# A change to a kernel

A Trainium2 kernel in raw Bass. Each change is traced through the code before it is run; then its result is given, and at the end why.

## The inputs

From the reference program:

~~~python
D_MODEL = 2048
BATCH = 1
SEQ = 512
DEPTH = 1
DEC_BATCH = 8
DEC_SEQ = 4
PAST_LEN = 2048
PAGE_SIZE = 128
D_MIX = D_MODEL
N_GROUPS = 4
D_GROUP = D_MIX // N_GROUPS
HEAD_DIM = 64
N_HEADS_FOX = D_GROUP // HEAD_DIM
N_HEADS_SB = D_GROUP // HEAD_DIM
POOL_WINDOWS = (2, 4, 8, 16)
POOL_MAX = max(POOL_WINDOWS)
POOL_CH = D_GROUP // len(POOL_WINDOWS)
CONV_W = 4
LRU_BLOCKS = 8
LRU_BLOCK_DIM = D_GROUP // LRU_BLOCKS
LRU_C = 8.0
D_FF = 4 * D_MODEL
D_IN = 9 * D_GROUP + N_HEADS_FOX
QBLOCK = 128
FORGET_BIAS = 2.0
EPS = 1e-6
kernel_name = 'hybrid_pool_rglru_fox_stickbreak_step'
~~~

The reference program's inputs, by name, type and shape:

~~~text
x_prompt: float32 [1, 512, 2048]
x_sample: float32 [8, 4, 2048]
cache_fox_kv: float32 [1, 160, 128, 2, 8, 64]
cache_fox_logf: float32 [1, 160, 128, 8]
cache_sb_kv: float32 [1, 160, 128, 2, 8, 64]
state_pool: float32 [1, 8, 15, 512]
state_conv: float32 [1, 8, 3, 512]
state_lru: float32 [1, 8, 512]
page_table: int32 [8, 16]
norm1_g: float32 [1, 2048]
w_in: float32 [1, 2048, 4616]
pool_w: float32 [1, 4, 128, 128]
pool_scale: float32 [1, 512]
conv_w: float32 [1, 4, 512]
conv_b: float32 [1, 512]
lru_wa: float32 [1, 8, 64, 64]
lru_ba: float32 [1, 512]
lru_wx: float32 [1, 8, 64, 64]
lru_bx: float32 [1, 512]
lru_lambda: float32 [1, 512]
fox_bf: float32 [1, 8]
fox_q_g: float32 [1, 64]
fox_k_g: float32 [1, 64]
out_g: float32 [1, 2048]
w_out: float32 [1, 2048, 2048]
norm2_g: float32 [1, 2048]
w_up: float32 [1, 2048, 8192]
w_down: float32 [1, 8192, 2048]
~~~

## The kernel

This version passes the check below. Parts that the changes do not touch are left out, as marked.

~~~python
from contextlib import ExitStack
import numpy as np
import concourse.bass as bass
from concourse import mybir
F32 = mybir.dt.float32
F32R = mybir.dt.float32r
I32 = mybir.dt.int32
ALU = mybir.AluOpType
ACT = mybir.ActivationFunctionType
AX_X = mybir.AxisListType.X
P = 128
D_MODEL, D_GROUP, D_FF = 2048, 512, 8192
SEQ, DEC_BATCH, DEC_SEQ = 512, 8, 4
# ... lines 14 to 19 stand in the diff
HEADS, HEAD_DIM = 8, 64
PAIRS = HEADS // 2
KEYS = PAST + NEW
KT = D_MODEL // P
GT = D_GROUP // P
ROWS = 32
POOL_MAX, CONV_W = 16, 4
LRU_C = 8.0
EPS = 1e-6
MASKED = -1.0e30
CHUNK = 2048
IN_GROUPS, OUT_GROUPS, FF_CHUNKS = 9, 4, 16
C_IN = 1
C_OUT = C_IN + 4 * IN_GROUPS
C_MLP = C_OUT + 4 * OUT_GROUPS
CHUNKS = C_MLP + 8 * FF_CHUNKS
U_POOL, X_LRU, G_LRU, FQ, FK, FV, SQ, SK, SV = range(9)
# ... lines 37 to 58 left out
def build_step(nc, xT, weights, params, consts, dconsts, neg_head, pool_w, lru_w, state_pool,
# ... lines 60 to 62 left out
    BASE = 16512
    A_CONST = BASE
    A_RAW = A_CONST + 8192 + 4096 + 2176
    A_PROJ = A_RAW + 6 * CHUNK * 4
    SLOT = GT * TOK * 4
    A_ACT = A_PROJ + IN_GROUPS * SLOT
    A_END = 229344
    A_KEEP = A_END - 19200
    def at(name, shape, dt, offset):
        return nc.alloc_sbuf_tensor_at(name, shape, dt, offset=offset)
    class Region:
        def __init__(self, start, end):
            self.next, self.end = start, end
        def take(self, name, shape, dt=F32):
            size = int(np.prod(shape[1:])) * 4
            t = at(name, shape, dt, self.next)
            self.next += (size + 31) // 32 * 32
            assert self.next <= self.end, (name, self.next, self.end)
            return t
# ... lines 82 to 84 left out
    logit = r.take("logit", [HEADS, TOK])
# ... lines 86 to 90 left out
    top = r.take("top", [1, P])
    r = Region(A_RAW, A_PROJ)
    w_raw = [r.take(f"w_raw{i}", [P, CHUNK]) for i in range(2)]
# ... lines 94 to 101 stand in the diff
    r = Region(A_ACT, A_KEEP)
    lx = r.take("lx", [P, GT, TOK])
    lr = r.take("lr", [P, GT, TOK])
    li = r.take("li", [P, GT, TOK])
    la = r.take("la", [P, GT, TOK])
    lm = r.take("lm", [P, GT, TOK])
    ext_conv = r.take("ext_conv", [P, GT, DEC_BATCH, CONV_W - 1 + DEC_SEQ])
    seq_a = r.take("seq_a", [P, GT, DEC_BATCH, DEC_SEQ + 1])
    seq_u = r.take("seq_u", [P, GT, DEC_BATCH, DEC_SEQ + 1])
    h0 = r.take("h0", [P, GT, DEC_BATCH])
    last_h = r.take("last_h", [P, GT])
# ... lines 113 to 142 left out
    r = Region(A_PROJ + SV * SLOT, A_PROJ + (SV + 1) * SLOT)
# ... lines 144 to 146 left out
    o_own = r.take("o_own", [P, D_GROUP])
    neg_head_sb = at("neg_head_sb", [HEADS, HEADS * P], F32, A_CONST + 8192)
    d_r = at("d_r", [P, PAGE * 4 + NEW], F32, A_CONST + 8192 + 4096)
# ... lines 150 to 164 stand in the diff
    def dc(name, a=0, n=1):
        return dconst[:, DCONST[name] + a:DCONST[name] + a + n]
    def pcol(name, k=0):
        return par[:, PARAM[name] + k:PARAM[name] + k + 1]
    minus_one = const[0:1, N_CONST - 1:N_CONST]
    def sem(name):
        return ctx.enter_context(nc.semaphore(name))
    consts_in = sem("consts_in")
    x_loaded = [sem(f"x_loaded{i}") for i in range(4)]
    w_loaded = [sem(f"w_loaded{i}") for i in range(2)]
# ... lines 175 to 182 stand in the diff
    rstd = sem("rstd")
    normed = sem("normed")
    a_high = sem("a_high")
    a_low = sem("a_low")
# ... lines 187 to 254 left out
    d_pt = sem("d_pt")
    d_ptsb = sem("d_ptsb")
    d_av = sem("d_av")
# ... lines 258 to 266 stand in the diff
    hid_l = sem("hid_l")
    n_outs = [0]
    class Own:
        def __init__(self, eng, s):
            self.eng, self.s, self.n = eng, s, 0
        def then(self, ins):
            ins.then_inc(self.s, 1)
            self.n += 1
            return self.n
        def wait(self, n=None):
            self.eng.wait_ge(self.s, self.n if n is None else n)
    ENGINES = 5
    def end_stage(eng, n):
        eng.sem_inc(stage_end, 1)
        eng.wait_ge(stage_end, ENGINES * n)
    def load_chunk(sp, c0, i=0, step=0):
        if not (c0 < 2 and step == 0):
            sp.wait_ge(w_low, c0 - 1 + step * i)
        sp.dma_start(w_raw[c0 % 2][:], weights[bass.ds(c0 + step * i, 1)].rearrange("a p n -> (a p) n")
                     ).then_inc(w_loaded[c0 % 2], 16)
    def high_part(act, c0, i=0, step=0):
        act.wait_ge(w_loaded[c0 % 2], 16 * (c0 // 2 + 1) + 8 * step * i)
        if not (c0 < 2 and step == 0):
            act.wait_ge(strips, 4 * (c0 - 1) + 4 * step * i)
        nc.scalar.activation(w_hi[c0 % 2][:], w_raw[c0 % 2][:], ACT.Copy).then_inc(w_high, 1)
    def low_part(dve, c0, i=0, step=0):
# ... lines 293 to 324 stand in the diff
            ready(act, t)
            if t >= t0 + 2:
                act.wait_ge(summed, k - 1)
            elif t0 > 0:
                act.wait_ge(a_low, k - 1)
            nc.scalar.activation(tmp[t % 2][:], src(t), ACT.Square).then_inc(squares, 1)
    def norm_act(act, own, src, jobs, tmp, k0, j0, ready, between=None, squared=False):
# ... lines 332 to 351 stand in the diff
            if t == t0:
                nc.vector.tensor_copy(tmp[2][:], tmp[t % 2][:]).then_inc(summed, 1)
            else:
                dve.wait_ge(summed, k0 + t)
                nc.vector.tensor_tensor(tmp[2][:], tmp[2][:], tmp[t % 2][:], ALU.add).then_inc(summed, 1)
    def norm_dve(dve, src, gain, jobs, tmp, k0, j0, between=None, summed_up=False):
        for j, (t0, n) in enumerate(jobs):
            if not summed_up:
# ... lines 360 to 373 stand in the diff
                nc.vector.scalar_tensor_tensor(out=tmp[t % 2][:], in0=src(t), scalar=gain(t), in1=tmp[3][:],
                                               op0=ALU.mult, op1=ALU.mult).then_inc(normed, 1)
                if t > t0:
                    low(t - 1)
            low(t0 + n - 1)
            dve.wait_ge(a_low, k0 + t0 + n)
    def norm_pe(pe, jobs, tmp, k0, j0):
        for j, (t0, n) in enumerate(jobs):
            pe.wait_ge(summed, k0 + t0 + n)
# ... lines 383 to 389 stand in the diff
    NORMY = [(GT * g, GT) for g in range(4)]
    NORM2 = [(0, KT)]
    y_slot = [Y_POOL, Y_LRU, Y_FOX, Y_SB]
    def y_src(t):
        return proj[:, y_slot[t // GT], t % GT]
    T_OUT = 1 + 4 * IN_GROUPS
    T_MLP = T_OUT + 4 * OUT_GROUPS
    T_LAST = T_MLP + 20 * FF_CHUNKS - 16
    UNITS = 4 * HEADS
    block = ctx.enter_context(nc.Block())
    @block.sync
    def _(sp):
        sp.dma_start(par[:], params).then_inc(consts_in, 16)
        sp.dma_start(const[:], consts).then_inc(consts_in, 16)
        for q in range(4):
# ... lines 405 to 414 stand in the diff
        sp.dma_start(neg_head_sb[:], neg_head).then_inc(signs_in, 16)
        sp.dma_start(pool_w_sb[:], pool_w).then_inc(small_in, 16)
        sp.dma_start(lru_w_sb[:], lru_w).then_inc(small_in, 16)
# ... lines 418 to 420 left out
        sp.dma_start(pool_p, proj[:, U_POOL, :, SEQ - POOL_MAX + 1:SEQ]).then_inc(src_out, 16)
        sp.dma_start(conv_p, proj[:, X_LRU, :, SEQ - CONV_W + 1:SEQ]).then_inc(src_out, 16)
        sp.dma_start(kv_out[3], proj[:, SV]).then_inc(kv_stored, 16)
        sp.dma_start(kv_out[2], proj[:, SK]).then_inc(kv_stored, 16)
        sp.dma_start(kv_out[1], proj[:, FV]).then_inc(kv_stored, 16)
        sp.wait_ge(table_in, 16)
        def load_keys(b, x, cache, first):
            for j in range(4):
                for c in range(4):
# ... lines 430 to 432 left out
                    sp.dma_start(k_ring[:, j, c].rearrange("p h k -> p (h k)"),
                                 cache[bass.ds(page, 1)].rearrange("a p n -> (a p) n")).then_inc(k_loaded[j], 16)
# ... lines 435 to 445 left out
        sp.dma_start(kv_out[0], proj[:, FK]).then_inc(outs, 16)
        sp.wait_ge(new_lf, 1)
        sp.dma_start(logf_out, logit[:]).then_inc(outs, 16)
        n_outs[0] += 2
        sp.wait_ge(lf_rows, 1)
        for b in range(DEC_BATCH):
            r0 = ROWS * (b % 4) + ROWS - HEADS
            k0 = 4 * PAGE + DEC_SEQ * b
            sp.dma_start(decay[r0:r0 + HEADS, b // 4, k0:k0 + DEC_SEQ],
                         logit[:, SEQ + DEC_SEQ * b:SEQ + DEC_SEQ * b + DEC_SEQ]).then_inc(decay_in, 16)
        load_keys(0, 1, sb_k, False)
        with sp.Fori(1, DEC_BATCH) as b:
            load_keys(b, 0, fox_k, False)
            load_keys(b, 1, sb_k, False)
# ... lines 460 to 477 stand in the diff
    @block.gpsimd
    def _(pool):
        own = Own(pool, pool_own)
# ... lines 481 to 486 left out
        nc.gpsimd.tensor_copy(ext_pool[:, :, :, PRE:],
                              proj[:, U_POOL, :, SEQ:].rearrange("p g (b t) -> p g b t", b=DEC_BATCH)
                              ).then_inc(ext_ready, 1)
        for g in range(GT):
# ... lines 491 to 501 left out
            for level in range(g + 1):
# ... lines 503 to 506 left out
                lo = 2 * back - 1
# ... lines 508 to 518 left out
            nc.gpsimd.tensor_tensor(d[:], d[:], u, ALU.subtract).then_inc(pool_diff, 1)
# ... lines 520 to 525 left out
        for j in range(8):
            nc.gpsimd.indirect_dma_start(decay[:, j // 4, PAGE * (j % 4):PAGE * (j % 4) + PAGE], None, logf_cache,
                                         bass.IndirectOffsetOnAxis(ap=idx[:, j:j + 1], axis=0)).then_inc(lf_gather, 16)
        pool.wait_ge(lf_gather, 16 * 9)
        pool.sem_inc(lf_rows, 1)
        pool.wait_ge(pool_diff, GT)
# ... lines 532 to 535 left out
        pool.sem_inc(q_cleared, 1)
        def load_values(b, x, cache, first):
            for c in range(4):
                for j in range(4):
# ... lines 540 to 542 left out
                    pool.dma_start(v_ring[:, c, j], cache[bass.ds(page, 1)].rearrange("a p n -> (a p) n")
# ... lines 544 to 547 left out
        with pool.Fori(1, DEC_BATCH) as b:
            load_values(b, 0, fox_v, False)
            load_values(b, 1, sb_v, False)
        end_stage(pool, 3)
    @block.scalar
    def _(act):
# ... lines 554 to 579 stand in the diff
        own.then(f(e1, lam, ACT.Abs))
        own.wait()
        own.then(f(e1, e1, ACT.Exp, scale=-1.0))
        own.wait()
        f(e1, e1, ACT.Ln, bias=1.0).then_inc(lam_ln, 1)
        act.wait_ge(vecs_ready, 1)
        for n in range(8):
            g, dst = n % 4, (lr, li)[n // 4]
            act.wait_ge(gate_mm, n + 1)
            f(dst[:, g].rearrange("p (h t) -> p h t", h=2), pair_of(n), ACT.Exp, scale=-1.0,
              bias=derived[:, n:n + 1]).then_inc(gate_read, 1)
        act.wait_ge(gates_sig, 1)
        for g in range(GT):
            f(la[:, g], lr[:, g], ACT.Exp, scale=derived[:, 8 + g:9 + g]).then_inc(decay_act, 1)
        for g in range(GT):
            f(lm[:, g], lr[:, g], ACT.Tanh, scale=derived[:, 12 + g:13 + g]).then_inc(decay_act, 1)
# ... lines 596 to 598 left out
        f(li[:], proj[:, G_LRU], ACT.Square).then_inc(gelu_in, 1)
        act.wait_ge(gelu_arg, 2)
        f(li[:], li[:], ACT.Tanh, scale=0.7978845608028654).then_inc(gelu_tanh, 1)
        act.wait_ge(src_out, 32)
        for g in range(GT):
            act.wait_ge(gate_mm, 8 + g + 1)
            f(proj[:, Y_POOL, g].rearrange("p (h t) -> p h t", h=2), pair_of(g), ACT.Copy,
              scale=pcol("pool_scale", g)).then_inc(gate_read, 1)
# ... lines 607 to 612 left out
        own.then(f(lf_e, lf_e, ACT.Exp, scale=-1.0))
        own.wait()
        f(lf_e, lf_e, ACT.Ln, bias=1.0).then_inc(lf_ln, 1)
        act.wait_ge(new_lf, 1)
        def v_store(n):
            act.wait_ge(v_turned, n + 1)
            x, tt = divmod(n, 5)
            if tt < 4:
                f(v_tok[x][:, tt], bank[:, 4 + n % 4], ACT.Copy).then_inc(v_stored, 1)
            else:
                f(v_new[x][:], bank[0:NEW, 4 + n % 4], ACT.Copy).then_inc(v_stored, 1)
        for t in range(8):
            src = proj[:, (FQ, FK)[t // 4], t % 4]
            if t >= 2:
                act.wait_ge(head_sum, t - 1)
            f(sq_tmp[t % 2][:], src, ACT.Square).then_inc(head_sq, 1)
# ... lines 629 to 632 left out
            rs = rs_tmp[t % 2][:].rearrange("p (h t) -> p h t", h=2)
            own.then(f(rs, bank[:, 2 * (t % 2):2 * (t % 2) + 2, 0:HALF], ACT.Ln, scale=1.0 / HEAD_DIM, bias=EPS))
            own.wait()
            f(rs, rs, ACT.Exp, scale=-0.5).then_inc(head_rs, 1)
# ... lines 637 to 639 left out
        def prompt_logs(i):
# ... lines 641 to 647 left out
            f(a, a, ACT.Ln, bias=1.0).then_inc(s_ln, 1)
# ... lines 649 to 655 left out
        def prompt_turned(k):
# ... lines 657 to 660 left out
            f(pts[:, 0:n], bank[:, 2, 0:n], ACT.Copy).then_inc(s_ptsb, 1)
# ... lines 662 to 680 left out
        def seq_logs(u):
# ... lines 682 to 687 left out
            f(d_l[:], d_l[:], ACT.Ln, bias=1.0).then_inc(d_ln, 1)
# ... lines 689 to 691 left out
        def seq_turned(u):
# ... lines 693 to 696 left out
            f(pt_new[:], bank[0:NEW, 7, NEW:NEW + P], ACT.Copy).then_inc(d_ptsb, 1)
        def seq_weight(u):
            act.wait_ge(d_shift, u + 1)
            if u % 2 == 0:
                f(dstat[:, 8:9], bank[:, 6, 200:201], ACT.Exp, bias=dstat[:, 3:4]).then_inc(d_weight, 1)
            else:
                f(dstat[:, 8:9], bank[:, 6, 200:201], ACT.Exp, scale=-1.0).then_inc(d_weight, 1)
        for i in range(UNITS + 1):
# ... lines 705 to 720 left out
                    seq_weights(u)
                prompt_weights(i)
            if i >= 1:
# ... lines 724 to 798 stand in the diff
        v.tensor_copy(ext_conv[:, :, :, PRE:], proj[:, X_LRU, :, SEQ:].rearrange("p g (b t) -> p g b t", b=DEC_BATCH)
                      ).then_inc(ext_ready, 1)
        own.then(v.tensor_scalar(derived[:, 0:8], par[:, PARAM["ba"]:PARAM["ba"] + 8], -1.0, None, ALU.mult))
        own.then(v.tensor_scalar(derived[:, 20:21], pcol("fox_q"), HEAD_DIM ** -0.5, None, ALU.mult))
        own.then(v.tensor_scalar(derived[:, 8:12], par[:, PARAM["lam"]:PARAM["lam"] + 4], -1.0, 0.0, ALU.mult, ALU.max))
        own.wait()
        dve.wait_ge(lam_ln, 1)
        own.then(v.tensor_tensor(derived[:, 8:12], derived[:, 8:12], derived[:, 16:20], ALU.add))
        own.wait()
        own.then(v.tensor_scalar(derived[:, 12:16], derived[:, 8:12], LRU_C, None, ALU.mult))
        own.wait()
        v.tensor_scalar(derived[:, 8:12], derived[:, 8:12], -LRU_C, None, ALU.mult).then_inc(vecs_ready, 1)
# ... lines 811 to 831 left out
        for e in (lr, li):
            own.then(v.tensor_scalar(e[:], e[:], 1.0, None, ALU.add))
            own.wait()
            ins = v.reciprocal(e[:], e[:])
            if e is lr:
                own.then(ins)
        ins.then_inc(gates_sig, 1)
        dve.wait_ge(gates_sig, 1)
        dve.wait_ge(conv_ready, 2 * GT)
# ... lines 841 to 850 left out
        v.tensor_tensor(lm[:], lm[:], li[:], ALU.mult).then_inc(gelu_arg, 1)
# ... lines 852 to 860 left out
        def row(t):
# ... lines 862 to 873 left out
        own.then(v.scalar_tensor_tensor(out=li[:], in0=li[:], scalar=1.0, in1=gate, op0=ALU.add, op1=ALU.mult))
        own.wait()
        dve.wait_ge(src_out, 32)
        own.then(v.scalar_tensor_tensor(out=proj[:, Y_LRU], in0=li[:], scalar=0.5, in1=lx[:], op0=ALU.mult, op1=ALU.mult))
# ... lines 878 to 898 left out
        for x in range(2):
            for h in range(2):
                o = HEAD_DIM * h
                for a in range(PAIRS):
                    src = proj[o:o + HEAD_DIM, (FQ, SQ)[x], a, SEQ:].rearrange("p (b t) -> p b t", b=DEC_BATCH)
# ... lines 904 to 962 left out
        def seq_sums(u):
# ... lines 964 to 973 left out
            v.tensor_tensor(d_p[:, SEQ:], bank[:, 7, 0:NEW], d_r[:, SEQ:], ALU.subtract).then_inc(d_diff, 1)
# ... lines 975 to 980 left out
        def seq_part(u):
            dve.wait_ge(d_weight, u + 1)
            own.wait()
            v.tensor_tensor(dstat[:, 7:8], dstat[:, 6:7], dstat[:, 8:9], ALU.mult).then_inc(d_part, 1)
# ... lines 985 to 997 left out
        def seq_own(u):
            dve.wait_ge(d_av, 4 * u + 4)
            v.tensor_tensor(o_own[:], bank[:, 6], dc("own_head", 0, D_GROUP), ALU.mult).then_inc(d_own, 1)
# ... lines 1001 to 1028 left out
                seq_total(u)
            if odd:
                seq_scale(u)
        dve.wait_ge(f_y, UNITS)
# ... lines 1033 to 1087 stand in the diff
            down(C_MLP + 8, T_MLP + 8, i, 16)
            up(C_MLP + 12, T_MLP + 24, 8, 0, i, 16)
# ... lines 1090 to 1117 stand in the diff
        for n in range(12):
            g = n % 4
            if n >= 4:
                pe.wait_ge(gate_read, n - 3)
# ... lines 1122 to 1127 left out
            for h in range(2):
                ins = mm(pair_of(n)[:, h], w, x[:, h * HALF:h * HALF + HALF], start=True, stop=True)
            ins.then_inc(gate_mm, 1)
        pe.wait_ge(gate_mm, 12)
        end_stage(pe, 2)
        def turn_values(n):
# ... lines 1134 to 1136 left out
            rows = P if tt < 4 else NEW
            for ft in range(GT):
                ins = nc.tensor.transpose(bank[0:rows, 4 + n % 4, P * ft:P * ft + P],
                                          proj[:, (FV, SV)[x], ft, P * tt:P * tt + rows], ident)
            ins.then_inc(v_turned, 1)
        for t in range(8):
# ... lines 1143 to 1146 left out
            for h in range(2):
                ins = mm(bank[:, 2 * (t % 2) + h, 0:HALF], same_head, sq_tmp[t % 2][:, h * HALF:h * HALF + HALF],
                         start=True, stop=True)
            ins.then_inc(head_sum, 1)
# ... lines 1151 to 1155 left out
        mm(bank[:, 7, 0:2], dc("before", 0, P), decay[:, :, 4 * PAGE - 1], start=True, stop=True).then_inc(decay_carry, 1)
# ... lines 1157 to 1174 left out
        def turn(k, x):
# ... lines 1176 to 1180 left out
            src, n = (pf, ps)[x][k % 2], k % 4 + 1
            for j in range(n):
                ins = nc.tensor.transpose(bank[:, 2, P * j:P * j + P], src[:, P * j:P * j + P], ident)
            ins.then_inc((f_pt, s_pt)[x], 1)
        def weigh(k, x):
# ... lines 1186 to 1193 left out
            for j in range(q + 1):
                ins = mm(bank[o:o + HEAD_DIM, 3, P * x:P * x + P], v_tok[x][:, j, HEAD_DIM * h:HEAD_DIM * h + HEAD_DIM],
                         (ptf, pts)[x][:, P * j:P * j + P], start=(j == 0), stop=(j == q))
            ins.then_inc((f_av, s_av)[x], 1)
        def seq_scores(u):
# ... lines 1199 to 1207 left out
            if x == 0:
                rows = slice(ROWS * s, ROWS * s + ROWS)
# ... lines 1210 to 1215 left out
            for a in range(PAIRS):
                for j in range(4):
                    ins = mm(bank[ROWS * j:ROWS * j + ROWS, 4], q_pad[x][:, b, a], k_ring[:, j, :, a],
                             start=(x == 1 and a == 0), stop=(a == 3))
            ins.then_inc(d_score, 1)
# ... lines 1221 to 1227 left out
        def seq_shift(u):
            if u >= 1:
                pe.wait_ge(d_own, u)
            if u % 2 == 0:
                pe.wait_ge(d_top, u // 2 + 1)
                mm(bank[:, 6, 200:201], top[:], minus_one, start=True, stop=True).then_inc(d_shift, 1)
            else:
                pe.wait_ge(d_diff, u // 2 + 1)
                mm(bank[:, 6, 200:201], dc("after", 0, P), d_r[:, 0:1], start=True, stop=True).then_inc(d_shift, 1)
# ... lines 1237 to 1241 left out
        def seq_sum(u):
            pe.wait_ge(d_part, u // 2 + 1)
            mm(bank[:, 6, 202:203], dc("same_row", 0, P), dstat[:, 7:8], start=True, stop=True).then_inc(d_total, 1)
        def seq_weigh(u):
# ... lines 1246 to 1248 left out
            for c in range(4):
# ... lines 1250 to 1252 left out
                for j in range(4):
                    ins = mm(bank[ROWS * j:ROWS * j + ROWS, 6], pt_t[:, c, ROWS * j:ROWS * j + ROWS], v_ring[:, c, j],
                             start=(c == 0), stop=(c == 3))
                ins.then_inc(d_av, 1)
        def seq_combine(u):
            pe.wait_ge(d_own, u + 1)
            pe.wait_ge(d_scale, u + 1)
            for a in range(PAIRS):
                ins = mm(bank[:, 5, DEC_SEQ * a:DEC_SEQ * a + DEC_SEQ], o_own[:, P * a:P * a + P], dstat[:, 12:16],
                         start=True, stop=True)
            ins.then_inc(d_comb, 1)
        for i in range(UNITS + 1):
# ... lines 1265 to 1284 left out
            if odd:
                if u % 2 == 0:
                    seq_sum(u)
# ... lines 1288 to 1312 stand in the diff
            up(C_MLP + 12, T_MLP + 24, i, 16)
            down(C_MLP + 16, T_MLP + 28, 4, 1, i, 16)
        up(CHUNKS - 12, T_LAST - 20)
        down(CHUNKS - 8, T_LAST - 16, 56, 0)
        down(CHUNKS - 4, T_LAST, 60, 1)
    ctx.close()
def constants():
# ... lines 1320 to 1328 left out
    _, g, t = np.indices((P, GT, POOL_MAX))
# ... lines 1330 to 1336 left out
    row, b, k = np.indices((P, DEC_BATCH, NEW))
# ... lines 1338 to 1341 left out
    row, c_ = np.indices((P, D_GROUP))
# ... lines 1343 to 1349 left out
    row, t = np.indices((P, DEC_SEQ))
    put_d("query", (row % DEC_SEQ == t).astype(np.float32))
    return c, d, neg_head
def kernel(**inputs):
    from concourse import bacc
    from concourse.bass_utils import run_bass_kernel_spmd
    a = {k: np.asarray(v) for k, v in inputs.items()}
    def feature_major(x, lead):
# ... lines 1358 to 1378 stand in the diff
    pad[:HEADS, 0] = a["fox_bf"][0]
    head_row = (np.arange(P) % HEADS).astype(np.float32)[:, None]
    params = np.concatenate([
        cols(a["norm1_g"][0]), cols(a["norm2_g"][0]), cols(a["out_g"][0]), cols(a["pool_scale"][0]),
        cols(a["conv_w"][0]), cols(a["conv_b"][0]), cols(a["lru_ba"][0]), cols(a["lru_bx"][0]),
        cols(a["lru_lambda"][0]), np.tile(a["fox_q_g"][0], 2)[:, None], np.tile(a["fox_k_g"][0], 2)[:, None],
        pad, head_row], axis=1)
    assert params.shape == (P, N_PARAM)
    def block_diagonal(w):
        out = np.zeros((P, GT, P), np.float32)
# ... lines 1389 to 1439 left out
~~~

## The check

Each version is built for the chip and then run in the instruction-level simulator with its race detector on. The run must end, and the outputs must be finite and agree with the reference within bounds. A version can fail by a data race, a semaphore race, a deadlock, NaN or inf, wrong values, a read of memory that it has not written, or a refusal by the build. The simulator fills memory that was never written with NaN and refuses most reads of bytes that still belong to an earlier tile. The race detector takes semaphore waits and drains, with what follows from them, as order. Queue order serves between TensorE's matmuls and transposes, except in the row-tile case below; on another engine it does not order a compute instruction's write after an earlier compute instruction's read, whatever the distance. It also counts as data races, when nothing orders them, two engines on one PSUM bank and 32-partition quadrant, reads included; two matmuls from different row tiles of one tiling mode into one bank and quadrant; and two Pool instructions in which different Q7 cores both read or both write the same 16 partitions, the cores being counted from each operand's start partition. A wait on an engine's compute instruction covers its earlier compute instructions. Most reads of SBUF or PSUM bytes last written under another tensor's name are refused, padding included.

## Change 1, to the kernel above

~~~diff
--- before.py
+++ after.py
@@ -14,6 +14,9 @@
 NEW = DEC_BATCH * DEC_SEQ
 TOK = SEQ + NEW
 HALF = TOK // 2
+EXTRA = 92
+THIRD = HALF - EXTRA
+SPAN = HALF + EXTRA
 PAGE, PAST = 128, 2048
 PAGES = PAST // PAGE
 POOL_PAGES = 160
@@ -94,8 +97,7 @@
     w_hi = [r.take(f"w_hi{i}", [P, CHUNK], F32R) for i in range(2)]
     w_lo = [r.take(f"w_lo{i}", [P, CHUNK], F32R) for i in range(2)]
     proj = at("proj", [P, IN_GROUPS, GT, TOK], F32, A_PROJ)
-    act_hi = at("act_hi", [P, KT, TOK], F32R, A_ACT)
-    act_lo = at("act_lo", [P, KT, TOK], F32R, A_ACT + KT * TOK * 4)
+    x_act = at("x_act", [P, KT, 2 * TOK], F32R, A_ACT)
     x_in = at("x_in", [P, KT, TOK], F32, A_PROJ + 5 * SLOT)
     r = Region(A_PROJ, A_PROJ + SLOT)
     n1_tmp = [r.take(f"n1_tmp{i}", [P, TOK]) for i in range(4)]
@@ -150,15 +152,26 @@
     r = Region(A_PROJ + G_LRU * SLOT, A_PROJ + (G_LRU + 1) * SLOT)
     sq_tmp = [r.take(f"sq_tmp{i}", [P, TOK]) for i in range(2)]
     rs_tmp = [r.take(f"rs_tmp{i}", [P, TOK]) for i in range(2)]
-    hid_hi = at("hid_hi", [P, 2, GT, TOK], F32R, A_PROJ)
-    hid_lo = at("hid_lo", [P, 2, GT, TOK], F32R, A_PROJ + 2 * SLOT)
+    hid = at("hid", [P, 2, GT, 2 * TOK], F32R, A_PROJ)
     x_res = at("x_res", [P, KT, TOK], F32, A_PROJ + 4 * SLOT)
     r = Region(A_PROJ + 8 * SLOT, A_ACT)
     n2_tmp = [r.take(f"n2_tmp{i}", [P, TOK]) for i in range(4)]
+    r = Region(A_CONST + 8192, A_RAW)
+    sum_tmp = [r.take(f"sum_tmp{i}", [P, TOK]) for i in range(2)]
     bank = ctx.enter_context(nc.psum_tensor("bank", [P, 8, 512], F32))
     def pair_of(n):
         q = n % 4
         return bank[:, 2 * q:2 * q + 2, 0:HALF]
+    def halves(x):
+        return x.rearrange("p (h t) -> p h t", h=2)
+    def high_of(row):
+        return halves(row[:, 0:2 * SPAN])[:, :, 0:HALF]
+    def low_a(row):
+        return halves(row[:, 0:2 * SPAN])[:, :, HALF:SPAN]
+    def low_b(row):
+        return halves(row[:, 2 * SPAN:])
+    def tile_of(n):
+        return 3 * (n % 2)
     def cc(name, a=0, n=1):
         return const[:, CONST[name] + a:CONST[name] + a + n]
     ident, ones, same_head = cc("ident", 0, P), cc("ones", 0, P), cc("same_head", 0, P)
@@ -175,8 +188,9 @@
     w_high = sem("w_high")
     w_low = sem("w_low")
     strips = sem("strips")
-    evac_a = sem("evac_a")
-    evac_b = sem("evac_b")
+    evac = sem("evac")
+    extra = sem("extra")
+    added = sem("added")
     squares = sem("squares")
     summed = sem("summed")
     sums_out = sem("sums_out")
@@ -258,9 +272,6 @@
     d_own = sem("d_own")
     d_comb = sem("d_comb")
     d_y = sem("d_y")
-    again_in = sem("again_in")
-    again_high = sem("again_high")
-    again_low = sem("again_low")
     xr_in = sem("xr_in")
     sq_in = sem("sq_in")
     hid_h = sem("hid_h")
@@ -293,32 +304,55 @@
         dve.wait_ge(w_high, c0 + 1 + step * i)
         nc.vector.tensor_tensor(w_lo[c0 % 2][:], w_raw[c0 % 2][:], w_hi[c0 % 2][:].bitcast(F32),
                                 ALU.subtract).then_inc(w_low, 1)
-    def multiply(pe, c0, rhs_hi, rhs_lo, first, last, i=0, step=0, tile0=None, split=None):
-        if split:
-            pe.wait_ge(a_low, split)
+    def products(base, hi, lo, row, begin, end):
+        spans = [(0, 0, SPAN), (1, SPAN, SPAN), (2, 2 * SPAN, 2 * THIRD)]
+        def high():
+            for b, t, n in spans:
+                ins = nc.tensor.matmul(bank[:, base + b, 0:n], hi, row[:, t:t + n], start=begin, stop=end)
+            return ins
+        def low():
+            for b, t, _ in spans[:2]:
+                ins = nc.tensor.matmul(bank[:, base + b, 0:HALF], lo, row[:, t:t + HALF], start=False, stop=False)
+            return ins
+        if begin:
+            high()
+            return low()
+        low()
+        return high()
+    def multiply_tile(pe, c0, n, per=0, i=0, step=0, split=None):
         pe.wait_ge(w_low, c0 + 1 + step * i)
-        hi = w_hi[c0 % 2][:].rearrange("p (k n) -> p k n", k=4)
-        lo = w_lo[c0 % 2][:].rearrange("p (k n) -> p k n", k=4)
+        hi = w_hi[c0 % 2][:].rearrange("p (k n) -> p k n", k=KT)
+        lo = w_lo[c0 % 2][:].rearrange("p (k n) -> p k n", k=KT)
+        pe.wait_ge(evac, n + 1 + per * i)
+        for k in range(KT):
+            if split is not None:
+                pe.wait_ge(a_low, split + k + 1)
+            ins = products(tile_of(n), hi[:, k], lo[:, k], x_act[:, k], k == 0, k == KT - 1)
+            if k % 4 == 3:
+                ins.then_inc(strips, 1)
+    def multiply_down(pe, c0, n, per, slot, i=0, step=0):
+        pe.wait_ge(w_low, c0 + 1 + step * i)
+        hi = w_hi[c0 % 2][:].rearrange("p (k n) -> p k n", k=GT)
+        lo = w_lo[c0 % 2][:].rearrange("p (k n) -> p k n", k=GT)
         for m in range(4):
-            n, per = tile0
-            n += m
-            out = pair_of(n)
-            if first:
-                pe.wait_ge(evac_a, n + 1 + per * i)
-                pe.wait_ge(evac_b, n + 1 + per * i)
-            for k in range(4):
-                cols = slice(m * P, m * P + P)
-                begin, end = first and k == 0, last and k == 3
-                for h in range(2):
-                    t = slice(h * HALF, h * HALF + HALF)
-                    nc.tensor.matmul(out[:, h], hi[:, k, cols], rhs_hi[:, k, t], start=begin, stop=False)
-                for h in range(2):
-                    t = slice(h * HALF, h * HALF + HALF)
-                    nc.tensor.matmul(out[:, h], hi[:, k, cols], rhs_lo[:, k, t], start=False, stop=False)
-                for h in range(2):
-                    t = slice(h * HALF, h * HALF + HALF)
-                    ins = nc.tensor.matmul(out[:, h], lo[:, k, cols], rhs_hi[:, k, t], start=False, stop=end)
+            pe.wait_ge(evac, n + m + 1 + per * i)
+            cols = slice(m * P, m * P + P)
+            for k in range(GT):
+                ins = products(tile_of(n + m), hi[:, k, cols], lo[:, k, cols], hid[:, slot, k], k == 0, k == GT - 1)
             ins.then_inc(strips, 1)
+    def copy_extra(act, out, n, done, rows=P):
+        act.wait_ge(strips, done)
+        b = tile_of(n)
+        nc.scalar.activation(out[:, :, 0:EXTRA], bank[0:rows, b:b + 2, HALF:SPAN], ACT.Copy)
+        nc.scalar.activation(out[:, :, EXTRA:], halves(bank[0:rows, b + 2, 0:2 * THIRD]), ACT.Copy).then_inc(extra, 1)
+    def sum_tile(dve, out, n, per=0, i=0, rows=P):
+        b = tile_of(n)
+        dve.wait_ge(extra, n + 1 + per * i)
+        nc.vector.tensor_tensor(out, out, bank[0:rows, b:b + 2, 0:HALF], ALU.add).then_inc(evac, 1)
+    def low_parts(row, src, s):
+        x, hi = halves(src), high_of(row).bitcast(F32)
+        nc.vector.tensor_tensor(low_a(row), x[:, :, 0:EXTRA], hi[:, :, 0:EXTRA], ALU.subtract)
+        nc.vector.tensor_tensor(low_b(row), x[:, :, EXTRA:], hi[:, :, EXTRA:], ALU.subtract).then_inc(s, 1)
     def square_tiles(act, src, t0, tiles, tmp, k0, ready):
         for t in tiles:
             k = k0 + t
@@ -332,20 +366,20 @@
         for j, (t0, n) in enumerate(jobs):
             if not squared:
                 square_tiles(act, src, t0, range(t0, t0 + n), tmp, k0, ready)
-            if between:
+            if between and j == len(jobs) - 1:
                 between()
             act.wait_ge(sums_out, j0 + j + 1)
             if t0 > 0:
                 act.wait_ge(normed, k0 + t0)
             rs = tmp[3][:].rearrange("p (h t) -> p h t", h=2)
-            nc.scalar.activation(rs, bank[:, 0:2, 0:HALF], ACT.Ln, scale=1.0 / (n * P), bias=EPS
+            nc.scalar.activation(rs, bank[:, 6:8, 0:HALF], ACT.Ln, scale=1.0 / (n * P), bias=EPS
                                  ).then_inc(own.s, 1)
             own.n += 1
             own.wait()
             nc.scalar.activation(rs, rs, ACT.Exp, scale=-0.5).then_inc(rstd, 1)
             for t in range(t0, t0 + n):
                 act.wait_ge(normed, k0 + t + 1)
-                nc.scalar.activation(act_hi[:, t], tmp[t % 2][:], ACT.Copy).then_inc(a_high, 1)
+                nc.scalar.activation(high_of(x_act[:, t]), halves(tmp[t % 2][:]), ACT.Copy).then_inc(a_high, 1)
     def sum_tiles(dve, t0, tiles, tmp, k0):
         for t in tiles:
             dve.wait_ge(squares, k0 + t + 1)
@@ -360,14 +394,13 @@
                 if j > 0:
                     dve.wait_ge(sums_out, j0 + j)
                 sum_tiles(dve, t0, range(t0, t0 + n), tmp, k0)
-            if between:
+            if between and j == len(jobs) - 1:
                 between()
             dve.wait_ge(rstd, j0 + j + 1)
             dve.wait_ge(summed, k0 + t0 + n)
             def low(t):
                 dve.wait_ge(a_high, k0 + t + 1)
-                nc.vector.tensor_tensor(act_lo[:, t], tmp[t % 2][:], act_hi[:, t].bitcast(F32),
-                                        ALU.subtract).then_inc(a_low, 1)
+                low_parts(x_act[:, t], tmp[t % 2][:], a_low)
             for t in range(t0, t0 + n):
                 if t >= t0 + 2:
                     dve.wait_ge(a_low, k0 + t - 1)
@@ -383,7 +416,7 @@
             if j0 + j > 0:
                 pe.wait_ge(rstd, j0 + j)
             for h in range(2):
-                ins = nc.tensor.matmul(bank[:, h, 0:HALF], ones, tmp[2][:, h * HALF:h * HALF + HALF],
+                ins = nc.tensor.matmul(bank[:, 6 + h, 0:HALF], ones, tmp[2][:, h * HALF:h * HALF + HALF],
                                        start=True, stop=True)
             ins.then_inc(sums_out, 1)
     NORM1 = [(0, KT)]
@@ -405,10 +438,10 @@
             sp.dma_start(x_in[:, 4 * q:4 * q + 4], xT[:, 4 * q:4 * q + 4]).then_inc(x_loaded[q], 16)
         load_chunk(sp, 0)
         load_chunk(sp, 1)
-        with sp.Fori(0, (C_OUT - 1) // 2) as i:
+        with sp.Fori(0, (C_OUT - 3) // 2) as i:
             load_chunk(sp, 2, i, 2)
             load_chunk(sp, 3, i, 2)
-        load_chunk(sp, C_OUT + 1)
+        load_chunk(sp, C_OUT - 1)
         end_stage(sp, 1)
         sp.dma_start(ids[:], page_ids).then_inc(table_in, 16)
         sp.dma_start(dconst[:], dconsts).then_inc(signs_in, 16)
@@ -460,18 +493,15 @@
         sp.wait_ge(kv_stored, 16 * 3)
         sp.wait_ge(outs, 16 * n_outs[0])
         end_stage(sp, 3)
-        for c in (C_OUT, C_OUT + 1):
-            sp.dma_start(w_raw[c % 2][:], weights[c:c + 1].rearrange("a p n -> (a p) n")).then_inc(again_in, 16)
+        load_chunk(sp, C_OUT)
+        load_chunk(sp, C_OUT + 1)
         for q in range(4):
             sp.dma_start(x_res[:, 4 * q:4 * q + 4], xT[:, 4 * q:4 * q + 4]).then_inc(xr_in, 16)
-        sp.wait_ge(again_low, 2)
         with sp.Fori(0, (CHUNKS - C_OUT - 2) // 2) as i:
             load_chunk(sp, C_OUT + 2, i, 2)
             load_chunk(sp, C_OUT + 3, i, 2)
-        if (CHUNKS - C_OUT) % 2:
-            load_chunk(sp, CHUNKS - 1)
         for q in range(4):
-            sp.wait_ge(evac_b, 4 + T_LAST + 4 * (q + 1))
+            sp.wait_ge(added, KT * (FF_CHUNKS + 1) - KT + 4 * (q + 1))
             sp.dma_start(y_out[:, 4 * q:4 * q + 4], x_res[:, 4 * q:4 * q + 4]).then_inc(outs, 16)
             n_outs[0] += 1
         sp.wait_ge(outs, 16 * n_outs[0])
@@ -554,26 +584,19 @@
         own = Own(act, act_own)
         def f(out, in_, func, **kw):
             return nc.scalar.activation(out, in_, func, **kw)
-        act.sem_inc(evac_a, 4)
         act.wait_ge(consts_in, 32)
         def first_parts():
             high_part(act, 0)
-            high_part(act, 1)
         norm_act(act, own, lambda t: x_in[:, t], NORM1, n1_tmp, 0, 0,
                  lambda e, t: e.wait_ge(x_loaded[t // 4], 16), first_parts)
-        act.wait_ge(strips, 4)
-        f(logit[:, 0:HALF], bank[0:HEADS, 0, 0:HALF], ACT.Copy).then_inc(evac_a, 1)
-        high_part(act, 2)
-        with act.Fori(0, IN_GROUPS) as g:
-            for j in range(4):
-                if j == 3:
-                    for m in range(4):
-                        act.wait_ge(strips, 4 * (C_IN + 3) + m + 1 + 16 * g)
-                        f(proj[:, bass.ds(g, 1), m, 0:HALF].rearrange("p a t -> p (a t)"), pair_of(1 + m)[:, 0], ACT.Copy
-                          ).then_inc(evac_a, 1)
-                high_part(act, C_IN + j + 2, g, 4)
-        act.wait_ge(evac_a, 4 + T_OUT)
-        act.wait_ge(w_high, C_OUT + 2)
+        for c in range(C_OUT):
+            if c + 1 < C_OUT:
+                high_part(act, c + 1)
+            if c == 0:
+                copy_extra(act, halves(logit[:]), 0, 4, HEADS)
+            else:
+                copy_extra(act, halves(proj[:, (c - 1) // 4, (c - 1) % 4]), c, 4 * c + 4)
+        act.wait_ge(w_high, C_OUT)
         end_stage(act, 1)
         e1 = derived[:, 16:20]
         lam = par[:, PARAM["lam"]:PARAM["lam"] + 4]
@@ -724,75 +747,65 @@
                 prompt_out(i - 1)
         act.wait_ge(s_y, UNITS)
         end_stage(act, 3)
-        act.wait_ge(again_in, 2 * 16)
-        for c in (C_OUT, C_OUT + 1):
-            f(w_hi[c % 2][:], w_raw[c % 2][:], ACT.Copy).then_inc(again_high, 1)
-        norm_act(act, own, y_src, NORMY, n2_tmp, KT, 1, lambda e, t: None)
-        for g in range(OUT_GROUPS):
+        norm_act(act, own, y_src, NORMY, n2_tmp, KT, 1, lambda e, t: None, lambda: high_part(act, C_OUT))
+        for t in range(KT):
+            high_part(act, C_OUT + t + 1)
+            if t >= 2:
+                act.wait_ge(added, t - 1)
+            copy_extra(act, halves(sum_tmp[(T_OUT + t) % 2][:]), T_OUT + t, 4 * (C_OUT + t) + 4)
+            square_tiles(act, lambda t: x_res[:, t], 0, range(t, t + 1), n2_tmp, 2 * KT,
+                         lambda e, t: e.wait_ge(added, t + 1))
+        norm_act(act, own, lambda t: x_res[:, t], NORM2, n2_tmp, 2 * KT, 5, None, squared=True)
+        def up(c0, t0, h0_, slot, k0, i=0, step=0):
+            hp = step // 2
+            def high(j):
+                act.wait_ge(sq_in, h0_ + j + 1 + hp * i)
+                f(high_of(hid[:, slot, j]), halves(n2_tmp[2 + j % 2][:]), ACT.Copy).then_inc(hid_h, 1)
             for j in range(4):
-                high_part(act, C_OUT + 4 * g + j + 2)
-            square_tiles(act, lambda t: x_res[:, t], 0, range(4 * g, 4 * g + 4), n2_tmp, 2 * KT,
-                         lambda e, t: e.wait_ge(evac_b, 4 + T_OUT + t + 1))
-        norm_act(act, own, lambda t: x_res[:, t], NORM2, n2_tmp, 2 * KT, 5, None, squared=True)
-        def up(c0, t0, h0_, slot, i=0, step=0):
-            per = 20 * step // 8
-            hp = step // 2
+                high_part(act, c0 + j + 1, i, step)
+                if j >= 1:
+                    high(j - 1)
+                if j < 2:
+                    act.wait_ge(added, k0 - 1 + j + 2 * step * i)
+                else:
+                    act.wait_ge(sq_in, h0_ + j - 1 + hp * i)
+                copy_extra(act, halves(sum_tmp[(t0 + j) % 2][:]), t0 + j, 4 * (c0 + j) + 4 + 4 * step * i)
+            high(3)
+        def down(c0, t0, k0, i=0, step=0, last=False):
+            per_k = 2 * step
             for j in range(4):
-                if j == 3:
-                    def relu(m):
-                        act.wait_ge(strips, 4 * (c0 + 3) + m + 1 + 4 * step * i)
-                        if not (h0_ + m < 2 and step == 0):
-                            act.wait_ge(sq_in, h0_ + m - 1 + hp * i)
-                        r2 = n2_tmp[m % 2][:].rearrange("p (h t) -> p h t", h=2)
-                        out = pair_of(t0 + m)
-                        f(r2[:, 0], out[:, 0], ACT.Relu).then_inc(evac_a, 1)
-                        f(r2[:, 1], out[:, 1], ACT.Relu).then_inc(evac_b, 1)
-                    def high(m):
-                        act.wait_ge(sq_in, h0_ + m + 1 + hp * i)
-                        f(hid_hi[:, slot, m], n2_tmp[2 + m % 2][:], ACT.Copy).then_inc(hid_h, 1)
-                    relu(0)
-                    for m in range(1, 4):
-                        relu(m)
-                        high(m - 1)
-                    high(3)
-                if not (c0 + j + 2 >= CHUNKS and step == 0):
-                    high_part(act, c0 + j + 2, i, step)
-        def down(c0, i=0, step=0):
-            for j in range(4):
-                if not (c0 + j + 2 >= CHUNKS and step == 0):
-                    high_part(act, c0 + j + 2, i, step)
-        up(C_MLP, T_MLP, 0, 0)
+                if not (last and j == 3):
+                    high_part(act, c0 + j + 1, i, step)
+                for m in range(4):
+                    n, k = t0 + 4 * j + m, k0 + 4 * j + m
+                    act.wait_ge(added, k - 1 + per_k * i)
+                    copy_extra(act, halves(sum_tmp[n % 2][:]), n, 4 * (c0 + j) + m + 1 + 4 * step * i)
+        up(C_MLP, T_MLP, 0, 0, KT)
         with act.Fori(0, FF_CHUNKS // 2 - 1) as i:
-            up(C_MLP + 4, T_MLP + 4, 4, 1, i, 16)
-            down(C_MLP + 8, i, 16)
-            up(C_MLP + 12, T_MLP + 24, 8, 0, i, 16)
-            down(C_MLP + 16, i, 16)
-        up(CHUNKS - 12, T_LAST - 20, 60, 1)
-        down(CHUNKS - 8)
-        down(CHUNKS - 4)
+            up(C_MLP + 4, T_MLP + 4, 4, 1, KT, i, 16)
+            down(C_MLP + 8, T_MLP + 8, KT, i, 16)
+            up(C_MLP + 12, T_MLP + 24, 8, 0, 2 * KT, i, 16)
+            down(C_MLP + 16, T_MLP + 28, 2 * KT, i, 16)
+        up(CHUNKS - 12, T_LAST - 20, 60, 1, KT * (FF_CHUNKS - 1))
+        down(CHUNKS - 8, T_LAST - 16, KT * (FF_CHUNKS - 1))
+        down(CHUNKS - 4, T_LAST, KT * FF_CHUNKS, last=True)
     @block.vector
     def _(dve):
         own = Own(dve, dve_own)
         v = nc.vector
-        dve.sem_inc(evac_b, 4)
+        dve.sem_inc(evac, 2)
         dve.wait_ge(consts_in, 32)
         def first_parts():
             low_part(dve, 0)
-            low_part(dve, 1)
         norm_dve(dve, lambda t: x_in[:, t], lambda t: pcol("norm1", t), NORM1, n1_tmp, 0, 0, first_parts)
-        dve.wait_ge(strips, 4)
-        v.tensor_copy(logit[:, HALF:], bank[0:HEADS, 1, 0:HALF]).then_inc(evac_b, 1)
-        low_part(dve, 2)
-        with dve.Fori(0, IN_GROUPS) as g:
-            for j in range(4):
-                if j == 3:
-                    for m in range(4):
-                        dve.wait_ge(strips, 4 * (C_IN + 3) + m + 1 + 16 * g)
-                        v.tensor_copy(proj[:, bass.ds(g, 1), m, HALF:].rearrange("p a t -> p (a t)"), pair_of(1 + m)[:, 1]
-                                      ).then_inc(evac_b, 1)
-                low_part(dve, C_IN + j + 2, g, 4)
-        dve.wait_ge(evac_b, 4 + T_OUT)
-        dve.wait_ge(w_low, C_OUT + 2)
+        for c in range(C_OUT):
+            if c + 1 < C_OUT:
+                low_part(dve, c + 1)
+            if c == 0:
+                sum_tile(dve, halves(logit[:]), 0, rows=HEADS)
+            else:
+                sum_tile(dve, halves(proj[:, (c - 1) // 4, (c - 1) % 4]), c)
+        dve.wait_ge(evac, 2 + C_OUT)
         end_stage(dve, 1)
         PRE = CONV_W - 1
         dve.wait_ge(small_in, 16 * 5)
@@ -1033,55 +1046,45 @@
         dve.wait_ge(d_y, 16)
         own.wait()
         end_stage(dve, 3)
-        for c in (C_OUT, C_OUT + 1):
-            dve.wait_ge(again_high, c - C_OUT + 1)
-            v.tensor_tensor(w_lo[c % 2][:], w_raw[c % 2][:], w_hi[c % 2][:].bitcast(F32), ALU.subtract
-                            ).then_inc(again_low, 1)
-        norm_dve(dve, y_src, lambda t: pcol("out_g", t), NORMY, n2_tmp, KT, 1)
-        def add_to_x(c0, t0, first_tile, i=0, step=0):
-            for m in range(4):
-                n = t0 + m
-                x = x_res[:, first_tile + m]
-                dve.wait_ge(strips, 4 * c0 + m + 1 + 4 * step * i)
-                dve.wait_ge(evac_b, n + 1 + step * 40 // 16 * i)
-                for h, free in enumerate((evac_a, evac_b)):
-                    t = slice(h * HALF, h * HALF + HALF)
-                    v.tensor_tensor(x[:, t], x[:, t], pair_of(n)[:, h], ALU.add).then_inc(free, 1)
+        norm_dve(dve, y_src, lambda t: pcol("out_g", t), NORMY, n2_tmp, KT, 1, lambda: low_part(dve, C_OUT))
+        def add_to_x(t, n, per=0, i=0):
+            dve.wait_ge(evac, 2 + n + 1 + per * i)
+            v.tensor_tensor(x_res[:, t], x_res[:, t], sum_tmp[n % 2][:], ALU.add).then_inc(added, 1)
         dve.wait_ge(xr_in, 64)
-        for g in range(OUT_GROUPS):
-            c = C_OUT + 4 * g
-            for j in range(4):
-                if j == 3:
-                    add_to_x(c + 3, T_OUT + 4 * g, 4 * g)
-                low_part(dve, c + j + 2)
-            sum_tiles(dve, 0, range(4 * g, 4 * g + 4), n2_tmp, 2 * KT)
+        for t in range(KT):
+            c, n = C_OUT + t, T_OUT + t
+            low_part(dve, c + 1)
+            sum_tile(dve, halves(sum_tmp[n % 2][:]), n)
+            add_to_x(t, n)
+            sum_tiles(dve, 0, range(t, t + 1), n2_tmp, 2 * KT)
         norm_dve(dve, lambda t: x_res[:, t], lambda t: pcol("norm2", t), NORM2, n2_tmp, 2 * KT, 5, summed_up=True)
         def up(c0, t0, h0_, slot, i=0, step=0):
             hp, per = step // 2, step * 40 // 16
+            def low(j):
+                dve.wait_ge(hid_h, h0_ + j + 1 + hp * i)
+                low_parts(hid[:, slot, j], n2_tmp[2 + j % 2][:], hid_l)
             for j in range(4):
-                if j == 3:
-                    def square(m):
-                        dve.wait_ge(evac_b, 4 + t0 + m + 1 + per * i)
-                        if not (h0_ + m < 2 and step == 0):
-                            dve.wait_ge(hid_l, h0_ + m - 1 + hp * i)
-                        v.tensor_tensor(n2_tmp[2 + m % 2][:], n2_tmp[m % 2][:], n2_tmp[m % 2][:], ALU.mult
-                                        ).then_inc(sq_in, 1)
-                    def low(m):
-                        dve.wait_ge(hid_h, h0_ + m + 1 + hp * i)
-                        v.tensor_tensor(hid_lo[:, slot, m], n2_tmp[2 + m % 2][:], hid_hi[:, slot, m].bitcast(F32),
-                                        ALU.subtract).then_inc(hid_l, 1)
-                    square(0)
-                    for m in range(1, 4):
-                        square(m)
-                        low(m - 1)
-                    low(3)
-                if not (c0 + j + 2 >= CHUNKS and step == 0):
-                    low_part(dve, c0 + j + 2, i, step)
-        def down(c0, t0, i=0, step=0):
+                n = t0 + j
+                low_part(dve, c0 + j + 1, i, step)
+                if j >= 1:
+                    low(j - 1)
+                sum_tile(dve, halves(sum_tmp[n % 2][:]), n, per, i)
+                dve.wait_ge(evac, 2 + n + 1 + per * i)
+                if not (h0_ + j < 2 and step == 0):
+                    dve.wait_ge(hid_l, h0_ + j - 1 + hp * i)
+                s = sum_tmp[n % 2][:]
+                v.scalar_tensor_tensor(out=n2_tmp[2 + j % 2][:], in0=s, scalar=0.0, in1=s, op0=ALU.max, op1=ALU.mult
+                                       ).then_inc(sq_in, 1)
+            low(3)
+        def down(c0, t0, i=0, step=0, last=False):
+            per = step * 40 // 16
             for j in range(4):
-                add_to_x(c0 + j, t0 + 4 * j, 4 * j, i, step)
-                if not (c0 + j + 2 >= CHUNKS and step == 0):
-                    low_part(dve, c0 + j + 2, i, step)
+                for m in range(4):
+                    n = t0 + 4 * j + m
+                    sum_tile(dve, halves(sum_tmp[n % 2][:]), n, per, i)
+                    if m == 0 and not (last and j == 3):
+                        low_part(dve, c0 + j + 1, i, step)
+                    add_to_x(4 * j + m, n, per, i)
         up(C_MLP, T_MLP, 0, 0)
         with dve.Fori(0, FF_CHUNKS // 2 - 1) as i:
             up(C_MLP + 4, T_MLP + 4, 4, 1, i, 16)
@@ -1090,28 +1093,14 @@
             down(C_MLP + 16, T_MLP + 28, i, 16)
         up(CHUNKS - 12, T_LAST - 20, 60, 1)
         down(CHUNKS - 8, T_LAST - 16)
-        down(CHUNKS - 4, T_LAST)
+        down(CHUNKS - 4, T_LAST, last=True)
     @block.tensor
     def _(pe):
         mm = nc.tensor.matmul
         pe.wait_ge(consts_in, 32)
         norm_pe(pe, NORM1, n1_tmp, 0, 0)
-        pe.wait_ge(w_low, 1)
-        hi = w_hi[0][:].rearrange("p (k n) -> p k n", k=KT)
-        lo = w_lo[0][:].rearrange("p (k n) -> p k n", k=KT)
-        for k in range(KT):
-            pe.wait_ge(a_low, k + 1)
-            for w, a in ((hi, act_hi), (hi, act_lo), (lo, act_hi)):
-                for h in range(2):
-                    last = k == KT - 1 and w is lo
-                    ins = mm(bank[:, h, 0:HALF], w[:, k], a[:, k, h * HALF:h * HALF + HALF],
-                             start=(k == 0 and w is hi and a is act_hi), stop=last)
-            if k % 4 == 3:
-                ins.then_inc(strips, 1)
-        with pe.Fori(0, IN_GROUPS) as g:
-            for j in range(4):
-                multiply(pe, C_IN + j, act_hi[:, 4 * j:4 * j + 4], act_lo[:, 4 * j:4 * j + 4], j == 0, j == 3,
-                         g, 4, (1, 4))
+        for c in range(C_OUT):
+            multiply_tile(pe, c, c, split=0 if c == 0 else None)
         pe.wait_ge(strips, 4 * C_OUT)
         end_stage(pe, 1)
         pe.wait_ge(small_in, 16 * 5)
@@ -1288,25 +1277,18 @@
                 seq_weigh(u)
         pe.wait_ge(s_av, UNITS)
         end_stage(pe, 3)
-        pe.wait_ge(again_low, 2)
         norm_pe(pe, NORMY, n2_tmp, KT, 1)
-        pe.wait_ge(rstd, 5)
-        for g in range(OUT_GROUPS):
+        for t in range(KT):
+            multiply_tile(pe, C_OUT + t, T_OUT + t, split=KT if t == 0 else None)
+        norm_pe(pe, NORM2, n2_tmp, 2 * KT, 5)
+        def up(c0, t0, i=0, step=0, split=None):
             for j in range(4):
-                multiply(pe, C_OUT + 4 * g + j, act_hi[:, 4 * j:4 * j + 4], act_lo[:, 4 * j:4 * j + 4], j == 0, j == 3,
-                         tile0=(T_OUT + 4 * g, 0), split=KT + 4 * (j + 1))
-        norm_pe(pe, NORM2, n2_tmp, 2 * KT, 5)
-        pe.wait_ge(rstd, 6)
-        def up(c0, t0, i=0, step=0):
-            for j in range(4):
-                multiply(pe, c0 + j, act_hi[:, 4 * j:4 * j + 4], act_lo[:, 4 * j:4 * j + 4], j == 0, j == 3,
-                         i, step, (t0, step * 40 // 16), split=2 * KT + 4 * (j + 1))
+                multiply_tile(pe, c0 + j, t0 + j, step * 40 // 16, i, step, split if j == 0 else None)
         def down(c0, t0, h0_, slot, i=0, step=0):
             pe.wait_ge(hid_l, h0_ + 4 + step // 2 * i)
             for j in range(4):
-                multiply(pe, c0 + j, hid_hi[:, slot], hid_lo[:, slot], True, True, i, step,
-                         (t0 + 4 * j, step * 40 // 16))
-        up(C_MLP, T_MLP)
+                multiply_down(pe, c0 + j, t0 + 4 * j, step * 40 // 16, slot, i, step)
+        up(C_MLP, T_MLP, split=2 * KT)
         with pe.Fori(0, FF_CHUNKS // 2 - 1) as i:
             up(C_MLP + 4, T_MLP + 4, i, 16)
             down(C_MLP + 8, T_MLP + 8, 0, 0, i, 16)
@@ -1358,21 +1340,20 @@
         x = np.moveaxis(x, -1, 0)
         return np.ascontiguousarray(np.swapaxes(x.reshape((-1, P) + x.shape[1:]), 0, 1))
     x = np.concatenate([a["x_prompt"].reshape(SEQ, D_MODEL), a["x_sample"].reshape(NEW, D_MODEL)])
-    def tiles(w, n):
+    def tiles(w):
         r, c = w.shape
-        return w.reshape(r // 512, 4, P, c // n, n).transpose(3, 0, 2, 1, 4).reshape(c // n, r // 512, P, 4 * n)
+        return w.reshape(r // P, P, c // P, P).transpose(2, 1, 0, 3).reshape(c // P, P, -1)
     w_in = a["w_in"][0]
     n_log = 6 * D_GROUP
-    logits = w_in[:, n_log:n_log + P].reshape(KT, P, P).transpose(1, 0, 2).reshape(1, P, CHUNK)
+    logits = tiles(w_in[:, n_log:n_log + P])
     heads = np.concatenate([w_in[:, :n_log], w_in[:, n_log + HEADS:]], axis=1)
-    up = tiles(a["w_up"][0], 512)
-    down = tiles(a["w_down"][0], 512).transpose(1, 0, 2, 3)
+    up = tiles(a["w_up"][0]).reshape(FF_CHUNKS, 4, P, CHUNK)
+    down = a["w_down"][0].reshape(FF_CHUNKS, 4, P, 4, 512).transpose(0, 3, 2, 1, 4).reshape(FF_CHUNKS, 4, P, CHUNK)
     mlp = [up[0]]
     for f in range(FF_CHUNKS - 1):
         mlp += [up[f + 1], down[f]]
     mlp.append(down[FF_CHUNKS - 1])
-    weights = np.concatenate([logits, tiles(heads, 512).reshape(-1, P, CHUNK),
-                              tiles(a["w_out"][0], 512).reshape(-1, P, CHUNK)] + mlp)
+    weights = np.concatenate([logits, tiles(heads), tiles(a["w_out"][0])] + mlp)
     def cols(v):
         return v.reshape(-1, P).T
     pad = np.zeros((P, 1), np.float32)
~~~

### Trace

1. Hunks in order.
- Constants: EXTRA=92, HALF=272, THIRD=180, SPAN=364.
- `x_act` replaces `act_hi`/`act_lo`, and `hid` replaces `hid_hi`/`hid_lo`. `sum_tmp` is new at A_CONST+8192.
- Tiles take banks 0-2 or 3-5; norm sums move to banks 6-7.
- `evac_a`/`evac_b` become `evac`, `extra` and `added`; the `again_*` semaphores go.
- `products`, `multiply_tile`, `multiply_down`, `copy_extra`, `sum_tile` and `low_parts` are new.
- SP loads, the ACT, DVE and PE bodies, and the host weight layout are rewritten.

2. Space. `x_act` is 16*1088*4 = 69632 bytes, the old sum of two. A_PROJ = 16512+14464+49152 = 80128, A_ACT = 158464, so it ends at 228096, below 229344. `hid` is 34816 bytes = 4 SLOTs and ends where `x_res` begins. `sum_tmp` needs 4352 of 6272 bytes. It overlays `neg_head_sb` and part of `d_r`, which are stage 2-3 data; its first write follows `end_stage(act, 3)`.

3. Row layout. A row holds hi0 272, lo_a0 92, hi1 272, lo_a1 92, then 2*180 of lo_b: 728+360 = 1088. `high_of`, `low_a` and `low_b` cover all of it, so no unwritten column is streamed. The matmul widths 364, 364 and 360 each stay below 512 fp32, one bank.

4. Do the accumulation bits survive? At k=0 `high()` has start=True in all three banks, then `low()` adds onto columns 0:272, whose bits are set. As the Trainium skill's PSUM page states, the first matmul clears the whole bank × quadrants and later ones add where set. Each bank gets only one start per tile. At the last k `low()` precedes `high()`, which stops over every column. Columns 0:272 hold hi·hi+lo·hi, 272:364 hold hi·lo_a, and the third bank holds hi·lo_b. `copy_extra` puts 92+180 columns per half into out, and `sum_tile` adds the 272. All three products are present once.

5. Bank reuse. DVE starts with `dve.sem_inc(evac, 2)`. Tile n waits `evac >= n+1`, that is, tile n-2 summed. `sum_tile` waits `extra >= n+1`, so ACT has finished with those banks before DVE reads them, and PE writes the other three. Norm sums use banks 6-7, whose reader is guarded by `sums_out` and whose next writer waits `rstd`. This also covers the dropped `pe.wait_ge(rstd, 5)` and `(rstd, 6)`; the `x_act` data wait for NORM2 is now `split=2 * KT`.

6. Stage 1 loads: chunks 0 and 1, 17 trips for 2..35, then 36. ACT in trip c does `high_part(c+1)`, waiting strips 4c, then `copy_extra(c)`, waiting 4c+4. For c=1: strips 4, then 8. PE chunk 1 needs w_low 2, made by DVE in trip 0 from w_high 2, which has no strips wait. For c=20: strips 80 is chunk 19 done, which needs neither copy 20 nor chunk 21. Last, c=36: no conversion, strips 148. No cycle appears.

7. Does `proj[:, 0, 0]` overwrite `n1_tmp[0]` too soon? ACT writes it after strips 8; chunk 0 on PE waited `a_low` up to 16, so every DVE low part is finished. `x_in` (slots 5-8) was read earlier still.

8. Stage 4 start. Chunk 37 is the 19th odd chunk: `high_part` waits 16*(18+1) = 304, matching 18 loads plus one. Chunk 38 waits 320 = 20 even loads. The `between` call runs at the last NORMY job on both ACT and DVE: DVE's sum of that job precedes its wait for w_high 38, and ACT's squares precede the conversion. The order agrees. SP then loads 39..180 in 71 trips.

9. Output projection, t=2: ACT waits `added >= 1`, so DVE has finished reading `sum_tmp[1]` for tile 37. `add_to_x` waits evac 2+n+1, the completion of its own `sum_tile`. ACT squares `x_res[:, t]` after `added >= t+1`; DVE then waits that square. For t=0 the rewritten `n2_tmp[0]` is safe, because `added` 1 follows norm_dve's final `a_low` wait. At t=15 chunk 53 is converted before NORM2, for PE's first up tile.

10. MLP up. `up(C_MLP)`, j=0: `added >= 15` frees `sum_tmp[1]` from tile 51; j=1: 16 frees tile 52; j=2 and 3 wait sq_in 1 and 2, which follow the DVE reads of tiles 53 and 54. `n2_tmp[2+j%2]` is rewritten after `hid_l >= h0+j-1`, and low follows high. The first two writes have no such wait; `n2_tmp[2]` was read by PE before `rstd` 6, and `n2_tmp[3]` by DVE before the final `a_low`, both waited. max(s,0)*s is relu squared.

11. Could `hid` be overwritten under a down still reading? `high(0)` comes after `copy_extra` j=0, which waits strips 4*c0+4. All earlier down chunks have then finished on PE. `low_parts` follows through `hid_h`.

12. MLP down, first: n=61, k=16, wait added 15. The previous users of `sum_tmp[1]` and `[0]` are up tiles 59 and 60, read before sq_in 8, which `high(3)` waited. At m=2 added 17 covers tile 61. `x_res[t]` re-added 16 tiles later is ordered through added → ACT → extra → DVE. In trip i=1, `up` waits added 15+32 = 47, and 48 is reached after trip 0's downs. Strips rise by 64, w_loaded by 128, evac by 40, hid_l and sq_in by 8 per trip, as the expressions say. Last trip i=6 ends at added 240; the tail uses k0 = 240, 240, 256. SP waits 260..272, and the total is 16*17 = 272.

13. Down progress: ACT converts chunk c+1 before copying the first tile of c; DVE converts after the first sum. Loads need only w_low c0-1. The last `high_part` and `low_part` are chunk 180. Does anything wait on chunk 181? `last and j == 3` closes it on both engines.

14. Host layout. `tiles` gives (col tile, p, k, n), matching `k=KT`. The down transpose gives (f, j, p, k, 512), matching `k=GT` with cols m*128 and output 4j+m. Counts: 1+36+16+128 = 181 chunks. The interleave up[f+1], down[f] matches the kernel's calls.

15. Operands. `sum_tile` has one PSUM input; ACT reads PSUM and writes fp32 SBUF; the in-place adds are one-to-one. Stage 2-3 lines left out cannot be checked, but stage 1 ends with evac 39, w_high 37 and strips 148 waited, so nothing in flight crosses it.

16. Weighing: no fault was found. The riskiest new access is ACT rewriting `sum_tmp` between up and down; `act.wait_ge(sq_in, h0_ + j + 1 + hp * i)` in `high(3)` closes it. The forecast is that the version passes, with a small residue for unseen lines.

Verdict before the run: it passes the check (chance of passing: 86 in 100).

### Result

The version passed the check. It also gave the right result on a Trainium2 chip.

## Why change 1 passed

A near version failed with a data race:

~~~text
RaceCondition: Single-core race (core 0)
WRITE(sum_tmp1_132) without proper synchronization with prior op READ(sum_tmp1_132) which is DVE instruction #1696, but this WRITE is only synchronized with DVE instructions through #1695.
Prior Instruction I-6698 : DVE TensorTensor wait:S[evac]>=358 out=[dt.float32@x_res_126_set+7616:[[8704, 128], [1, 544]]] in=[dt.float32@x_res_126_set+7616:[[8704, 128], [1, 544]], dt.float32@sum_tmp1_132_set:[[544, 128], [1, 544]]] op=AluOpType.add  update:S[added]++1
[cut]
~~~

From that version to this one:

~~~diff
--- before.py
+++ after.py
@@ -779,6 +779,5 @@
                 for m in range(4):
                     n, k = t0 + 4 * j + m, k0 + 4 * j + m
-                    if 4 * j + m >= 2:
-                        act.wait_ge(added, k - 1 + per_k * i)
+                    act.wait_ge(added, k - 1 + per_k * i)
                     copy_extra(act, halves(sum_tmp[n % 2][:]), n, 4 * (c0 + j) + m + 1 + 4 * step * i)
         up(C_MLP, T_MLP, 0, 0, KT)
~~~

The easiest place to break is ACT's reuse of the two `sum_tmp` buffers when one `down` follows another directly. That happens once: `down(CHUNKS - 8, T_LAST - 16, ...)`, then `down(CHUNKS - 4, T_LAST, ...)`. Every other `down` follows an `up`.

In the near version the first two copies of each `down` skipped `act.wait_ge(added, ...)`. The message names the read: x offset 7616 = 14*544, and evac 358 = 2+355+1, so it is the add of tile 355 from `sum_tmp[1]`. The unordered write is likely `copy_extra` for tile 357, the first of the last `down` (T_LAST = 357). It waits on strips, and PE's tile 357 waits evac 358, which tile 355's `sum_tile` raises. ACT is therefore ordered through that sum, likely #1695, but not through the add, #1696.

In this version k = 256 there, so ACT waits added 255 = 240+15, exactly tile 355's add. The next copy waits 256, for tile 356's.

The rule comes from the check and the message: a write must be ordered after an earlier read on another engine. After an `up`, the `sq_in` waits had already given that order.

The trace in hindsight. Step 12 decided it only in part. It stated the `added` wait and showed the first `down` safe through sq_in 8, but of the last `down` it gave only "k0 = 240, 240, 256". It never tested tile 357 against the add of tile 355, where `high(3)` does not come between. Step 16 is right that `high(3)` closes the place between `up` and `down`, but its ranking is false, since the near version raced between two `down` calls: "The riskiest new access is ACT rewriting `sum_tmp` between up and down". The near version kept `high(3)` and raced between two `down` calls, where added 255 and 256 close it. The pass settles step 15's doubt about left-out lines as far as the check goes, and the chip gave the right result.

To carry over. When two alternating buffers are passed between engines, check the first two writes of each section against every section that can precede it, the tail included, and find a wait that reaches the last reader and not only the instruction before it.
